# A change to a kernel

A Trainium2 kernel in raw Bass. Each change is traced through the code before it is run; then its result is given, and at the end why.

## The inputs

From the reference program:

~~~python
D_MODEL = 1024
BATCH = 1
SEQ = 128
DEPTH = 2
DEC_BATCH = 1
DEC_SEQ = 512
PAST_LEN = 128
GRID_W = 64
N_BRANCH = 4
BR_W = 256
MLA_H = 4
MLA_NOPE = 64
MLA_ROPE = 32
MLA_V = 64
MLA_Q_LORA = 256
MLA_KV_LORA = 128
GDN_H = 4
GDN_DK = 64
GDN_DV = 64
GDN_CHUNK = 64
SHORT_K = 3
HY_W = 256
HY_BANDS = 16
HY_EMB = 1 + 2 * HY_BANDS
HY_FH = 64
HY_SLOW_DECAY = math.log(1e-2) / 1.5
HY_FAST_DECAY = math.log(1e-2) / 0.3
DA_H = 4
DA_DK = 32
DA_DV = 64
D_FF = 4 * D_MODEL
ROPE_BASE = 10000.0
Q_BLOCK = 128
EPS = 1e-6
IN_SPLITS = (MLA_Q_LORA, MLA_KV_LORA, MLA_ROPE,
             GDN_H * GDN_DK, GDN_H * GDN_DK, GDN_H * GDN_DV, GDN_H * GDN_DV, 2 * GDN_H, 2 * GDN_H,
             3 * HY_W,
             DA_H * 2 * DA_DK, DA_H * 2 * DA_DK, DA_H * DA_DV,
             N_BRANCH * D_MODEL)
kernel_name = 'hybrid_diffusion_prefix_trunk'
~~~

The reference program's inputs, by name, type and shape:

~~~text
x_prompt: float32 [1, 128, 1024]
x_sample: float32 [1, 512, 1024]
cache_mla_ckv: float32 [1, 2, 128, 128]
cache_mla_kpe: float32 [1, 2, 128, 32]
cache_diff_k: float32 [1, 2, 128, 4, 2, 32]
cache_diff_v: float32 [1, 2, 128, 4, 64]
state_gdn: float32 [1, 2, 2, 4, 64, 64]
c: float32 [1, 1024]
c_ctx: float32 [1024]
w_ada: float32 [2, 1024, 6144]
b_ada: float32 [2, 6144]
norm_mix_w: float32 [2, 1024]
norm_mlp_w: float32 [2, 1024]
w_in: float32 [2, 1024, 7088]
mla_q_norm_w: float32 [2, 256]
mla_w_uq: float32 [2, 256, 384]
mla_kv_norm_w: float32 [2, 128]
mla_w_ukv: float32 [2, 128, 512]
gdn_conv_w: float32 [2, 3, 768]
gdn_a_log: float32 [2, 2, 4]
gdn_dt_bias: float32 [2, 2, 4]
gdn_norm_w: float32 [2, 64]
hy_conv_w: float32 [2, 3, 768]
hy_conv_b: float32 [2, 768]
hy_f_w1: float32 [2, 33, 64]
hy_f_b1: float32 [2, 64]
hy_f_w2: float32 [2, 64, 64]
hy_f_b2: float32 [2, 64]
hy_f_w3: float32 [2, 64, 512]
hy_f_freq: float32 [2, 64]
hy_d: float32 [2, 256]
da_lq1: float32 [2, 32]
da_lk1: float32 [2, 32]
da_lq2: float32 [2, 32]
da_lk2: float32 [2, 32]
da_norm_w: float32 [2, 64]
w_branch: float32 [2, 4, 256, 1024]
w_out: float32 [2, 1024, 1024]
mlp_w1: float32 [2, 1024, 4096]
mlp_w2: float32 [2, 4096, 1024]
final_norm_w: float32 [1024]
~~~

## The kernel

This version passes the check below. Parts that the changes do not touch are left out, as marked.

~~~python
import math
from contextlib import ExitStack
import numpy as np
import concourse.bass as bass
from concourse import mybir
F32 = mybir.dt.float32
F32R = mybir.dt.float32r
ALU = mybir.AluOpType
ACT = mybir.ActivationFunctionType
AX = mybir.AxisListType
P = 128
D = 1024
KC = D // P
DEPTH = 2
LAT, CTX = 512, 128
T = LAT + CTX
NT = T // P
SEGS = ((0, LAT), (LAT, T))
HALF = T // 2
KEYS = LAT + 128 + CTX
H = 4
GRID_W = 64
EPS = 1e-6
BANDS = 16
RING = 4
N_EARLY, N_LATE = 16, 32
LANDING = (0, 6, 11, 14, 16)
N_ADA = N_EARLY + N_LATE
N_WIN, N_GATE, N_OUT = 24, 32, 8
GROUPS = 4
N_GROUP = 2 * KC + N_EARLY // GROUPS
BRANCHES = (1, 2, 0, 3)
N_FLOW = 22
PACK = 4
N_TURN = N_LATE + N_EARLY // PACK
B_GATE = N_WIN
B_OUT = B_GATE + N_GATE + N_LATE
B_MLP = B_OUT + N_OUT
N_BLOCKS = B_MLP + GROUPS * N_GROUP
PER_SLOT = N_BLOCKS // RING
def mlp_at(q):
    return B_MLP + q + (q + 2) // 4
# ... lines 43 to 56 stand in the diff
    return g * GROUP_PAIRS if g else WHOLE
def is_first(p):
    return p == first_pair(p // GROUP_PAIRS)
def order_of_highs():
    order = [(0, j) for j in range(2 * WHOLE)]
    for g in range(GROUPS):
        for p in range(first_pair(g), (g + 1) * GROUP_PAIRS):
            order += [(p, n) for n in (FIRST_HIGHS if is_first(p) else NEXT_HIGHS)]
        order += [(g, KC + m) for m in range(KC)]
    return {key: W_MLP + n + 1 for n, key in enumerate(order)}
HIGH_AT = order_of_highs()
CV = LAT + CTX + 2
PAD = CV + 2
def tok_cols(t):
    return t * P if t < NT - 1 else LAT + 2
def layout(fields):
    at, out = 0, {}
    for name, width in fields:
        out[name] = (at, width)
        at += width
    return out, at
PAR, PAR_W = layout([
    ("bada", 48), ("nmix", 8), ("nmlp", 8), ("wab", KC * 32), ("uq", 2 * 384), ("ukv", 512), ("w1", 64), ("w2", 64), ("w3", 512),
    ("ckv_c", 128), ("kpe_c", 128), ("dk_c", 256), ("dv_c", 256), ("s0", 256),
    ("lam", 128), ("danw", 1), ("alog", 8), ("dtb", 8),
    ("qn", 2), ("kvn", 1), ("gcw", 18), ("gnw", 1), ("hcw", 18), ("hcb", 6), ("hb1", 1), ("hb2", 1),
    ("hfr", 1), ("hyd", 2), ("lamc", 2)])
CON, CON_W = layout([
    ("eps", 1), ("eps4", 1), ("sel", 8), ("ones", 128), ("ident", 128), ("blk", 128), ("tri", 256), ("maskt", 256), ("identc", 64), ("negidc", 64),
    ("lvlc", 6 * 128), ("rot", 128), ("cos", LAT), ("sin", LAT), ("wf", 5), ("alt", 1), ("altrow", LAT), ("pick", 16),
    ("fin", 8)])
CON_FIRST = CON["ident"][0]
PAR_FIRST = PAR["wab"][0]
QUART = LAT // 2
DFT, DFT_W = layout([("ce", 2 * 2 * QUART), ("co", 2 * 2 * QUART), ("ci", 2 * 2 * QUART), ("csp", 2 * CTX), ("win", NT * 512), ("z", T)])
TWO_PI_HI = 6.28125
TWO_PI_LO = 2 * math.pi - TWO_PI_HI
ROUND = 12582912.0
DVE_LINKS = 238
ACT_LINKS = 23
class Signal:
    def __init__(self, sem, per_layer, base=0, unit=1):
        self.sem, self.per_layer, self.base, self.unit = sem, per_layer, base, unit
    def nth(self, l, n):
        return self.sem, (l * self.per_layer + (self.base + n)) * self.unit
class Chain:
    def __init__(self, eng, sem, per_layer):
        self.eng, self.sem, self.per_layer, self.n, self.l = eng, sem, per_layer, 0, 0
# ... lines 105 to 108 left out
def trunk(nc, ins, outs, links):
    ctx = ExitStack()
    with ctx:
# ... lines 112 to 143 left out
        z_high = sbr("z_high", [P, KC, T])
        z_low = sbr("z_low", [P, KC, T])
        flow = sb("flow", [P, 2 * T])
        flow_high = sbr("flow_rest", [P, FLOW - 2 * T])
        w_high = sbr("w_high", [P, 2, KC, P])
        w_low = sbr("w_low", [P, 2, KC, P])
# ... lines 150 to 227 left out
        ks = flat_bout(3)[:, 512:1024].rearrange("p (d h v) -> p d h v", d=2, h=4)
# ... lines 229 to 284 left out
        block_done = signal("block_done", N_BLOCKS, RING + N_EARLY)
# ... lines 286 to 413 left out
        op_sum = signal("weight_quadrants_summed", 4 * (PAIRS - WHOLE))
        op_low_in = signal("quadrant_operand_low_ready", 6 * (PAIRS - WHOLE))
        prod_done = signal("quadrant_product_ps", 7 * (PAIRS - WHOLE))
        quad_in = signal("quadrant_sums_taken", 5 * (PAIRS - WHOLE))
        hid_relu = signal("hid_relu_and_first_products_kept", 2 * WHOLE + 4 * (PAIRS - WHOLE))
        hid_square = signal("hid_square", 32)
        hid_high = signal("hid_high", 32)
        hid_ready = signal("hid_ready", 32)
# ... lines 422 to 432 left out
        def low_no(g, q):
            before = (2 * WHOLE + KC + (g - 1) * KC) if g else 0
            return W_MLP + before + (q if q < 2 * WHOLE and g == 0 else q - KC + (0 if g else 2 * WHOLE)) + 1
        def block_low(l, g, q):
            return w_low_in.nth(l, low_no(g, q))
        def op_high(l, p, name):
            return w_high_in.nth(l, HIGH_AT[p, name])
        def op_low(l, p, name):
            if name == "A22":
                return block_done.nth(l, pair_at(p) + 2)
            lows = FIRST_LOWS if is_first(p) else NEXT_LOWS
            return op_low_in.nth(l, 6 * (p - WHOLE) + lows.index(name) + 1)
        def summed(l, p, name):
            return op_sum.nth(l, 4 * (p - WHOLE) + SUMS.index(name) + 1)
        def product_done(l, p, i):
            return prod_done.nth(l, 7 * (p - WHOLE) + i)
        def quadrant_in(l, p, i):
            return quad_in.nth(l, 5 * (p - WHOLE) + i)
        def relu_in(l, p, i):
            return hid_relu.nth(l, 2 * WHOLE + 4 * (p - WHOLE) + i)
        def whole_at(l, j):
            return block_done.nth(l, mlp_at(j) + 1)
        def second_at(l, g, m):
            return block_done.nth(l, mlp_at(KC + m) + g * N_GROUP + 1)
# ... lines 457 to 465 left out
        def op_slots(p, name):
            if name == "S1":
                return of_512(con_high[:, at_s1:at_s1 + 512]), of_512(con_high[:, at_s1 + 512:at_s1 + 1024])
            if name == "S2":
                return of_512(flow_high[:, 0:512]), of_512(flow_high[:, 512:1024])
            if name == "S3":
                return ring_low[:, 0:2, KC:KC + 2, :], ring_low[:, 2:4, KC:KC + 2, :]
            if name == "A22" and p % 2 == 0:
                at = at_t + KC * HALF
                return of_512(par_high[:, at:at + 512]), of_512(con_high[:, at_s1 + 1024:at_s1 + 1536])
            b, k = {"A11": (0, 0), "A12": (0, 4), "A22": (1, 0), "S4": (1, 4)}[name]
            return quad4(w_high[:, b, k:k + 4]), quad4(w_low[:, b, k:k + 4])
        def sum_slot(name):
            if name == "S1":
                return of_512(con[:, at_s1 + 512:at_s1 + 1024])
            if name == "S2":
                return of_512(arena[:, 2 * KC * T + 2 * T + 512:2 * KC * T + 2 * T + 1024])
            if name == "S3":
# ... lines 484 to 505 left out
        T_ORDER = (2, 1, 3, 4)
# ... lines 507 to 541 left out
        def dense_banks(b):
            return psD[:, b, :].rearrange("p (s n) -> p s n", s=2)
# ... lines 544 to 550 left out
        def _(sp):
# ... lines 552 to 554 left out
            def load(l, place, dram, at, subs, more=0):
                sp.wait_ge(block_done.sem, l * N_BLOCKS + more + (N_EARLY + place + 1))
# ... lines 557 to 592 left out
        def _(pool):
# ... lines 594 to 596 left out
            held(pool, block_done.sem, RING + LANDING[-2])
# ... lines 598 to 600 left out
            def low_part(l, n, slot, ready=None):
                pool.wait_ge(*(ready or w_high_in.nth(l, n + 1)))
                step = 2 if l == 0 and n < 2 else KC
                for k in range(0, KC, step):
                    last = g.tensor_tensor(w_low[:, n % 2, k:k + step], ring[:, slot, k:k + step, :],
                                           w_high[:, n % 2, k:k + step].bitcast(F32), ALU.subtract)
# ... lines 607 to 612 left out
            for l in range(DEPTH):
                held(pool, *residual.nth(l, 0))
                held(pool, *block_done.nth(l, 0))
# ... lines 616 to 655 left out
                def scan_keys(n):
# ... lines 657 to 659 left out
                    for d in range(2):
                        kt = ktok[:, tiles_of(s)[d]].rearrange("p (h v) -> p h v", h=H)
                        last = g.tensor_tensor(ks[:, d], kt,
# ... lines 663 to 761 left out
                for g_ in range(GROUPS):
                    for j in (*range(0 if g_ else 2 * WHOLE), *range(KC, 2 * KC)):
# ... lines 764 to 768 left out
        def _(pe):
            mm = nc.tensor.matmul
            def split_part(out, par_, k, w_, x_, first=False, final=False):
                for s in range(2):
                    last = mm(out[:, s, 0:HALF], w_[:, par_, k, :], x_[:, k, s * HALF:(s + 1) * HALF], start=first,
                              stop=final)
                return last
            def split_tile(out, par_, k, x_high, x_low):
                for w_, x_ in ((w_high, x_high), (w_high, x_low), (w_low, x_high)):
                    for s in range(2):
                        last = mm(out[:, s, 0:HALF], w_[:, par_, k, :],
                                  x_[:, k, s * HALF:(s + 1) * HALF], start=k == 0 and x_ is x_high and w_ is w_high,
                                  stop=k == KC - 1 and w_ is w_low)
                return last
            def dense_split(out, par_, x_high, x_low, low_ready, ready=None):
                for k in range(KC):
                    if ready:
                        pe.wait_ge(*ready(k))
                    split_part(out, par_, k, w_high, x_high, k == 0)
                    split_part(out, par_, k, w_high, x_low)
                pe.wait_ge(*low_ready)
                for k in range(KC):
                    last = split_part(out, par_, k, w_low, x_high, False, k == KC - 1)
                last.then_inc(block_done.sem, 1)
# ... lines 793 to 825 left out
            def first_blocks(l, which):
                n = W_MLP if which else 0
                for kk in range(0, KC, 2):
                    for b in range(2):
# ... lines 830 to 833 left out
                        for k in (kk, kk + 1):
                            if b == 0:
                                pe.wait_ge(*h_high_in.nth(l, which * KC + k + 1))
                            split_part(dense_banks(b), b, k, w_high, h_high, k == 0)
                            split_part(dense_banks(b), b, k, w_low, h_high)
                for b in range(2):
                    for k in range(KC):
# ... lines 841 to 844 left out
                        last = split_part(dense_banks(b), b, k, w_high, h_low, False, k == KC - 1)
                    last.then_inc(block_done.sem, 1)
            def win_block(l, n):
                pe.wait_ge(*w_high_in.nth(l, n + 1))
                pe.wait_ge(*dense_out.nth(l, n - 1))
                dense_split(dense_banks(n % 2), n % 2, h_high, h_low, w_low_in.nth(l, n + 1))
            for _ in range(RING):
                pe.nop().then_inc(block_done.sem, 1)
# ... lines 853 to 952 left out
            def gdn(l):
# ... lines 954 to 1152 left out
                def outputs(s):
# ... lines 1154 to 1169 left out
                    if s != 3:
                        pe.wait_ge(*ks_in.nth(l, s + 1 if s < 3 else 4))
                        for d in range(2):
                            for q in range(2):
                                last = mm(free_bank[:, (d * 2 + q) * P:(d * 2 + q + 1) * P],
                                          ks[:, d, 2 * q:2 * q + 2].rearrange("p h v -> p (h v)"),
                                          vn[:, d, 2 * q:2 * q + 2].rearrange("p h v -> p (h v)"), start=True, stop=True)
                    last.then_inc(o_ps.sem, 1)
                tail_parts = [(w_high, k, src) for k in range(KC) for src in (h_high, h_low)]
                tail_parts += [(w_low, k, h_high) for k in range(KC)]
                def projection_parts(a, b):
# ... lines 1181 to 1185 left out
                    for n in range(a, b):
                        w_, k, src = tail_parts[n]
                        last = split_part(aux_banks(1), 0, k, w_, src, n == 0, n == 3 * KC - 1)
                    if b == 3 * KC:
                        last.then_inc(block_done.sem, 1)
# ... lines 1191 to 1290 left out
            def projected(l, i, out):
# ... lines 1292 to 1302 left out
                last.then_inc(block_done.sem, 2)
            def gate_part(l, q):
# ... lines 1305 to 1312 left out
                if c < 4:
                    for k in (2 * c, 2 * c + 1):
                        split_tile(dense_banks(1), i % 2, k, h_high, h_low)
# ... lines 1316 to 1469 left out
            def merge(l):
                pe.wait_ge(*pv_in.nth(l, U))
                for i in range(N_FLOW, N_GATE):
# ... lines 1473 to 1476 left out
                    for k in range(KC):
                        if i == N_FLOW and k == KC // 2:
                            diff_sum(l)
                        split_tile(dense_banks(b), b, k, h_high, h_low)
# ... lines 1481 to 1487 left out
            def out_proj(l):
                for m in range(KC):
# ... lines 1490 to 1494 left out
                    dense_split(aux_banks(m % 2), m % 2, z_high, z_low, w_low_in.nth(l, W_OUT + m + 1),
                                (lambda k: merged_ready.nth(l, k + 1)) if m == 0 else None)
            def quadrant_pair(l, p, early=None):
                def product(i, out, name, b_high, b_low, fresh):
                    w_, rest = op_slots(p, name)
                    pe.wait_ge(*op_high(l, p, name))
                    for k in range(4):
                        for n, src in enumerate((b_high, b_low)):
                            mm(out, w_[:, k // 2, k % 2], src[:, k], start=fresh and k == 0 and n == 0, stop=False,
                               skip_group_check=True)
                    pe.wait_ge(*op_low(l, p, name))
                    for k in range(4):
                        last = mm(out, rest[:, k // 2, k % 2], b_high[:, k], start=False, stop=k == 3,
                                  skip_group_check=True)
                    last.then_inc(prod_done.sem, 1)
                def part(r, c):
                    return b_quadrant(h_high, r, c), b_quadrant(h_low, r, c)
                def total(i):
                    if p == WHOLE:
                        pe.wait_ge(*h_high_in.nth(l, 2 * KC + T_ORDER.index(i) + 1))
                        pe.wait_ge(*h_split.nth(l, 2 * KC + T_ORDER.index(i) + 1))
                    return t_high(i), t_low(i)
                g = p // GROUP_PAIRS
                if p == WHOLE:
                    pe.wait_ge(*hid_relu.nth(l, 2 * WHOLE - 1))
                elif is_first(p):
                    pe.wait_ge(*residual.nth(l, KC + (g - 1) * KC + 7))
                else:
                    pe.wait_ge(*relu_in(l, p - 1, 2))
                product(1, q_x, "A11", *part(0, 0), True)
                product(2, q_y, "S2", *total(2), True)
                if p == WHOLE:
                    pe.wait_ge(*hid_relu.nth(l, 2 * WHOLE))
                elif is_first(p):
                    pe.wait_ge(*residual.nth(l, KC + (g - 1) * KC + 8))
                else:
                    pe.wait_ge(*quadrant_in(l, p - 1, 4))
                product(3, q_q, "S1", *total(1), True)
                if not is_first(p):
                    pe.wait_ge(*quadrant_in(l, p - 1, 5))
                product(4, q_r, "S3", *total(3), True)
                if early is not None:
                    pe.wait_ge(*op_low(l, p, "A22"))
                    early()
                pe.wait_ge(*quadrant_in(l, p, 1))
                product(5, q_x, "A12", *part(1, 0), False)
                pe.wait_ge(*quadrant_in(l, p, 2))
# ... lines 1542 to 1547 stand in the diff
                    rows_of(psA[:, 1, 0:P], ring[:, early_at(j) % RING], j, PACK).then_inc(block_done.sem, 1)
                def turn_early(j):
                    if j == PACK - 1:
                        turn_rows(l, psA[:, 0, bass.ds(g * (2 * PACK), 2 * PACK)], N_LATE, PACK, g)
                if g == 0:
                    first_blocks(l, 1)
                    early(0)
                    for j in range(2, 2 * WHOLE):
                        pe.wait_ge(*block_high(l, 0, j))
                        pe.wait_ge(*hid_relu.nth(l, j - 1))
                        dense_split(dense_banks(j % 2), j % 2, h_high, h_low, block_low(l, 0, j))
                for p in range(first_pair(g), (g + 1) * GROUP_PAIRS):
                    i = p % GROUP_PAIRS
                    quadrant_pair(l, p, (lambda: early(i // 2)) if i % 2 == 0 and (g or i) else None)
                last_pair = (g + 1) * GROUP_PAIRS - 1
                for m in range(KC):
                    pe.wait_ge(*block_high(l, g, KC + m))
                    if m < 2:
# ... lines 1566 to 1573 stand in the diff
                        turn_early(2 + m // 4)
            def mlp(l):
                for g in range(GROUPS):
                    mlp_group(l, g)
            pe.wait_ge(residual.sem, 1)
            for i in range(N_EARLY // RING):
                for j in range(RING):
                    n = i * RING + j
                    if n in LANDING:
                        pe.wait_ge(ring_in[LANDING.index(n)].sem, 16)
                    rows_of(psA[:, i, 0:P], first_weights[:, n * KC:(n + 1) * KC], j, PACK).then_inc(block_done.sem, 1)
                    if i == 1 and j == 1:
                        pe.wait_ge(const_in.sem, 16)
                        first_norm_sum()
            for i in range(N_EARLY // RING):
                pe.wait_ge(first_rows_in.sem, i + 2)
                mm(psA[:, 0, 2 * PACK * i:2 * PACK * (i + 1)], first_rows[:, i * P:(i + 1) * P], c_("sel"), start=True,
                   stop=True).then_inc(turned_ps.sem, 1)
            for l in range(DEPTH):
                hyena(l)
                pe.wait_ge(*hy_done.nth(l, 1))
                gdn(l)
                for n in range(16, 18):
                    win_block(l, n)
                mla(l)
                attention(l)
                merge(l)
                out_proj(l)
                pe.wait_ge(*mod_ready.nth(l, 2))
                norm_sum(l, 0)
                mlp(l)
                pe.wait_ge(*residual.nth(l, 39))
                norm_sum(l, 1)
        @block.scalar
        def _(act):
            a = nc.scalar.activation
            chain = Chain(act, act_chain.sem, links[1])
            def evac(l, n, dst):
                act.wait_ge(*block_done.nth(l, n + 1))
                a(halves(dst), dense_banks(n % 2)[:, :, 0:HALF], ACT.Copy).then_inc(dense_out.sem, 1)
            def evac_apart(l, n, lat, ctx_):
                act.wait_ge(*block_done.nth(l, n + 1))
                src = dense_banks(n % 2)
# ... lines 1617 to 1627 left out
            def high_part(l, place, n, turns=0, back=2):
                j = place % RING
                act.wait_ge(ring_in[j].sem, (l * PER_SLOT + turns + (1 + place // RING + 1)) * 16)
                act.wait_ge(block_done.sem, l * N_BLOCKS + turns * RING + (RING + N_EARLY + place - back + 1))
                a(w_high[:, n % 2], ring[:, j, 0:KC, :], ACT.Copy).then_inc(w_high_in.sem, 1)
            def projection_high(l, i):
                act.wait_ge(*block_done.nth(l, B_GATE + 2 * i))
# ... lines 1635 to 1695 left out
            def gdn(l):
# ... lines 1697 to 1732 left out
                def gate_in(c):
                    act.wait_ge(*block_done.nth(l, 12 + c + 1))
                    a(halves(gz[:, c]), dense_banks(c)[:, :, 0:HALF], ACT.Copy).then_inc(dense_out.sem, 1)
# ... lines 1736 to 1801 left out
                act.wait_ge(*block_done.nth(l, 15))
# ... lines 1803 to 1816 left out
            def gate_part(l, q):
# ... lines 1818 to 1822 left out
                if c == 3:
# ... lines 1824 to 1826 left out
                    a(halves(tg_flow), dense_banks(1)[:, :, 0:HALF], ACT.Tanh, scale=0.5).then_inc(gate_act.sem, 1)
# ... lines 1828 to 1904 left out
                    a(m_q[0:96, hh], psD[0:96, hh % 2, 0:T], ACT.Copy).then_inc(mla_q_in.sem, 1)
                for hh in range(H):
                    act.wait_ge(*mla_k_ps.nth(l, hh + 1))
                    a(m_k[0:64, hh], psD[0:64, hh % 2, 0:KEYS], ACT.Copy).then_inc(mla_k_in.sem, 1)
                for n in range(3):
                    act.wait_ge(*mla_v_ps.nth(l, n + 1))
                    a(m_v[:, 2 * n:2 * n + 2], psA[:, n, :].rearrange("p (t c) -> p t c", t=2), ACT.Copy)\
                        .then_inc(mla_v_in.sem, 1)
                a(d_k[:, :, LAT:T], p_("dk_c").rearrange("p (c t) -> p c t", c=2), ACT.Copy)
                a(d_v[:, 4], p_("dv_c"), ACT.Copy)
                act.wait_ge(*lam_sum.nth(l, 1))
                a(lam_s[:, 68:70], lam_s[:, 64:66], ACT.Exp).then_inc(mla_rs.sem, 1)
                act.wait_ge(*rot_in.nth(l, 1))
                a(m_k[64:96], kpe[64:96].unsqueeze(1).to_broadcast([32, H, KEYS]), ACT.Copy)\
                    .then_inc(mla_k_in.sem, 1)
                evac(l, 22, d_vf[:, 0])
                high_part(l, B_GATE, W_GATE)
                evac(l, 23, d_vf[:, 1])
            def merge(l):
                act.wait_ge(*stored_kv.nth(l, 2))
                for i in range(N_FLOW, N_GATE):
                    high_part(l, B_GATE + 2 * (i + 1), W_GATE + i + 1, 0, 4)
                    projection_high(l, i)
                    if i == N_FLOW:
                        diff_root(l)
                    act.wait_ge(*gate_ps.nth(l, i + 1))
                    if i >= N_FLOW + 2:
                        act.wait_ge(*proj_used.nth(l, i - 1))
                    a(halves(tg[:, i % 2]), dense_banks(i % 2)[:, :, 0:HALF], ACT.Tanh, scale=0.5).then_inc(gate_act.sem, 1)
            def mlp_high(l, q, g):
                if q in (KC, KC + 1):
                    act.wait_ge(*product_done(l, (g + 1) * GROUP_PAIRS - 1, 7 if q > KC else 5))
                    back = 1
                else:
                    back = 2 if q < 2 else mlp_at(q) - mlp_at(q - 2)
                high_part(l, mlp_at(q), W_MLP + q, g * (N_GROUP // RING), back)
            def operand_high(l, p, name):
                if name[0] == "S":
                    act.wait_ge(*summed(l, p, name))
                    src = sum_slot(name)
                else:
                    place = pair_at(p) + (name[1] == "2")
                    act.wait_ge(ring_in[place % RING].sem, (l * PER_SLOT + (1 + place // RING + 1)) * 16)
# ... lines 1948 to 1954 stand in the diff
                a(op_slots(p, name)[0], src, ACT.Copy).then_inc(w_high_in.sem, 1)
            def hidden_high(l, b):
                act.wait_ge(*hid_square.nth(l, b + 1))
                a(z_high[:, b % KC], hid_sq[:, b % 2], ACT.Copy).then_inc(hid_high.sem, 1)
            def hidden_square(l, b, relu):
                act.wait_ge(*relu)
                a(hid_sq[:, b % 2], hid_sq[:, b % 2], ACT.Square).then_inc(hid_square.sem, 1)
            def whole_block(l, j):
                act.wait_ge(*whole_at(l, j))
                if j >= 2:
                    act.wait_ge(*hid_ready.nth(l, j - 1))
                a(halves(hid_sq[:, j % 2]), dense_banks(j % 2)[:, :, 0:HALF], ACT.Relu).then_inc(hid_relu.sem, 1)
                hidden_square(l, j, hid_relu.nth(l, j + 1))
                hidden_high(l, j)
            def first_product(l, p):
                act.wait_ge(*product_done(l, p, 1))
                act.wait_ge(*hid_ready.nth(l, 2 * p - 1))
                a(hid_sq[:, 0, 0:HALF], q_x, ACT.Copy).then_inc(hid_relu.sem, 1)
            def upper_left(l, p):
                act.wait_ge(*product_done(l, p, 5))
                a(hid_sq[:, 0, 0:HALF], q_x, ACT.Relu).then_inc(hid_relu.sem, 1)
            def upper_right(l, p):
                act.wait_ge(*quadrant_in(l, p, 4))
                a(hid_sq[:, 0, HALF:T], hid_sq[:, 0, HALF:T], ACT.Relu).then_inc(hid_relu.sem, 1)
                hidden_square(l, 2 * p, relu_in(l, p, 3))
            def lower_half(l, p, following=None):
                act.wait_ge(*quadrant_in(l, p, 5))
                a(hid_sq[:, 1], hid_sq[:, 1], ACT.Relu).then_inc(hid_relu.sem, 1)
                hidden_square(l, 2 * p + 1, relu_in(l, p, 4))
                if following:
                    first_product(l, following)
                hidden_high(l, 2 * p + 1)
            def total_high(i):
                a(t_high(i), t_sum(i), ACT.Copy).then_inc(h_high_in.sem, 1)
            def mlp_group(l, g):
                at_end = g == GROUPS - 1
# ... lines 1991 to 2008 stand in the diff
                        lower_half(l, p - 1, p)
                    else:
                        first_product(l, p)
                    if (p + 1) % GROUP_PAIRS:
                        for name in NEXT_HIGHS[0:5]:
                            operand_high(l, p + 1, name)
                        upper_left(l, p)
                        operand_high(l, p + 1, "A12")
                        upper_right(l, p)
                        operand_high(l, p + 1, "S4")
                    else:
                        upper_left(l, p)
                        mlp_high(l, KC, g)
                        upper_right(l, p)
                        hidden_high(l, 2 * p)
                        lower_half(l, p)
                for m in range(1, KC):
                    mlp_high(l, KC + m, g)
                    if at_end and m >= 2:
                        square(l, m - 2, 8 + g * 8 + m - 1)
                if at_end:
                    nc.scalar.preload_act_table(ACT.Ln)
                    for m in (KC - 2, KC - 1):
                        square(l, m, 8 + g * 8 + m + 1)
                else:
                    for name in FIRST_HIGHS:
                        operand_high(l, first_pair(g + 1), name)
            def mlp(l):
                for g in range(GROUPS):
                    mlp_group(l, g)
            act.wait_ge(cond_in.sem, 16)
            a(cond_t[:], cond[:], ACT.Tanh, scale=0.5).then_inc(g_tanh.sem, 1)
            act.wait_ge(x_in.sem, 16)
            act.wait_ge(const_in.sem, 16)
            for c in range(KC):
                square(0, c, 0)
            for l in range(DEPTH):
                chain.l, chain.n = l, 0
                root(l, 0)
                win_high(l, 0)
                modulate(l, 0)
                act.wait_ge(const_rest_in.sem, 32)
                hyena(l)
# ... lines 2052 to 2065 left out
        def _(dve):
# ... lines 2067 to 2475 left out
            def gate_part(l, q):
# ... lines 2477 to 2480 left out
                if c == 4:
                    dve.wait_ge(*block_done.nth(l, B_GATE + 2 * i + 2))
# ... lines 2483 to 2618 left out
            def merge(l):
                for i in range(N_FLOW, N_GATE):
# ... lines 2621 to 2623 left out
                    dve.wait_ge(*block_done.nth(l, B_GATE + 2 * i + 2))
# ... lines 2625 to 2628 left out
                    link(v.tensor_tensor(x[:, d], x[:, d], mt, ALU.add))
                    if i < N_GATE - KC:
                        continue
                    link(v.tensor_copy(z_high[:, d], x[:, d]))
                    v.tensor_tensor(z_low[:, d], x[:, d], z_high[:, d].bitcast(F32), ALU.subtract)\
                        .then_inc(merged_ready.sem, 1)
                dve.wait_ge(*turned_ps.nth(l, N_LATE))
                TAIL = (N_GATE - N_FLOW) // 2
                for b, i0, n, step in ((1, 0, N_FLOW, 1), (1, N_FLOW, TAIL, 2), (0, N_FLOW + 1, TAIL, 2)):
                    rows = slice(16 + i0, 16 + i0 + (n - 1) * step + 1, step)
                    src = psD[:, b, 960 + 2 * i0:960 + 2 * (i0 + (n - 1) * step + 1)]
                    src = src.rearrange("p (j s) -> p j s", s=2)[:, 0:(n - 1) * step + 1:step]
                    last = v.tensor_tensor(mod[:, rows], src, p_("bada")[:, rows].unsqueeze(2).to_broadcast([P, n, 2]),
                                           ALU.add)
                link(last)
                v.tensor_scalar(gt_half[:], mod[:, 16:24], 0.5, None, ALU.mult)
                norm_scale(1, "nmlp").then_inc(mod_ready.sem, 1)
                dve.wait_ge(*mod_ready.nth(l, 2))
            def sum_squares(l, c, at_end):
                n = at_end * (KC - 2) + c
                dve.wait_ge(*x_squared.nth(l, (1 + at_end) * KC + c + 1))
                if c > 1:
                    dve.wait_ge(*squares_in.nth(l, n - 1))
                v.tensor_tensor(h[:, c], h[:, c], h[:, c - 1], ALU.add).then_inc(squares_in.sem, 1)
            def out_proj(l):
                for m in range(KC):
                    if m >= 2:
                        sum_squares(l, m - 1, 0)
                    dve.wait_ge(*block_done.nth(l, B_OUT + m + 1))
                    dve.wait_ge(*x_back.nth(l, m + 1))
                    add_residual(x[:, m], aux_banks(m % 2), gt_half[:, m]).then_inc(residual.sem, 1)
            def quadrant_totals(l):
                def total(i, a_, b_, after=None):
                    if after:
                        dve.wait_ge(*h_last.nth(l, 2 * KC + after))
                    v.tensor_tensor(t_sum(i), a_, b_, ALU.subtract).then_inc(h_last.sem, 1)
                def restore(to, r, c):
                    return v.tensor_tensor(restored(to), b_quadrant(h_high, r, c).bitcast(F32),
                                           b_quadrant(h_low, r, c).bitcast(F32), ALU.add)
                dve.wait_ge(*h_split.nth(l, 2 * KC))
                restore(0, 0, 0)
                link(restore(1, 0, 1))
                total(1, restored(1), restored(0))
# ... lines 2672 to 2680 stand in the diff
                v.tensor_tensor(t_low(i), t_sum(i), t_high(i).bitcast(F32), ALU.subtract).then_inc(h_split.sem, 1)
            def hidden_low(l, b):
                dve.wait_ge(*hid_high.nth(l, b + 1))
                v.tensor_tensor(z_low[:, b % KC], hid_sq[:, b % 2], z_high[:, b % KC].bitcast(F32), ALU.subtract)\
                    .then_inc(hid_ready.sem, 1)
            def weight_sum(l, p, name):
                a_, b_ = {"S1": ("A21", "A22"), "S2": ("S1", "A11"), "S3": ("A11", "A21"), "S4": ("A12", "S2")}[name]
                def operand(n):
                    return sum_slot(n) if n[0] == "S" else raw_quadrant(p, n)
                if name == "S1":
                    for place in (pair_at(p), pair_at(p) + 1):
                        dve.wait_ge(ring_in[place % RING].sem, (l * PER_SLOT + (1 + place // RING + 1)) * 16)
                else:
                    dve.wait_ge(*summed(l, p, SUMS[SUMS.index(name) - 1]))
                if not is_first(p):
                    dve.wait_ge(*product_done(l, p - 1, {"S1": 3, "S2": 2, "S3": 4, "S4": 6}[name]))
                elif name == "S4":
                    dve.wait_ge(*(second_at(l, p // GROUP_PAIRS - 1, 7) if p > WHOLE else whole_at(l, 2 * WHOLE - 1)))
                v.tensor_tensor(operand(name), operand(a_), operand(b_), ALU.add if name == "S1" else ALU.subtract)\
                    .then_inc(op_sum.sem, 1)
            def operand_low(l, p, name):
                high, low = op_slots(p, name)
                dve.wait_ge(*op_high(l, p, name))
                if name == "S2":
                    dve.wait_ge(*summed(l, p, "S4"))
                if name == "A22":
                    dve.wait_ge(*block_done.nth(l, pair_at(p)))
                src = sum_slot(name) if name[0] == "S" else raw_quadrant(p, name)
                ins = v.tensor_tensor(low, src, high.bitcast(F32), ALU.subtract)
                if name == "A22":
                    ins.then_inc(block_done.sem, 2)
                else:
                    ins.then_inc(op_low_in.sem, 1)
            def quadrant_pair(l, p):
                upper, lower = hid_sq[:, 0], hid_sq[:, 1]
                more = (p + 1) % GROUP_PAIRS
                def prepare(*names):
                    for n in names if more else ():
                        operand_low(l, p + 1, n)
                def add(*names):
                    for n in names if more else ():
# ... lines 2722 to 2729 stand in the diff
                dve.wait_ge(*product_done(l, p, 2))
                v.tensor_tensor(lower[:, 0:HALF], upper[:, 0:HALF], q_y, ALU.add).then_inc(quad_in.sem, 1)
# ... lines 2732 to 2737 stand in the diff
                v.tensor_tensor(lower[:, HALF:T], lower[:, HALF:T], q_r, ALU.add).then_inc(quad_in.sem, 1)
                add("S3")
                prepare("S1", "A12", "S3")
                dve.wait_ge(*product_done(l, p, 6))
                v.tensor_tensor(upper[:, HALF:T], lower[:, 0:HALF], q_q, ALU.add).then_inc(quad_in.sem, 1)
                add("S4")
                prepare("S2")
                dve.wait_ge(*product_done(l, p, 7))
                v.tensor_tensor(lower[:, 0:HALF], lower[:, 0:HALF], q_r, ALU.add).then_inc(quad_in.sem, 1)
                prepare("A22", "S4")
            def mlp(l):
                quadrant_totals(l)
                for g in range(GROUPS):
                    mlp_group(l, g, g == GROUPS - 1)
            def mlp_group(l, g, at_end):
                def keep_early(j):
                    dve.wait_ge(block_done.sem,
# ... lines 2755 to 2775 stand in the diff
                for p in range(first_pair(g), (g + 1) * GROUP_PAIRS):
                    quadrant_pair(l, p)
                hidden_low(l, (g + 1) * KC - 2)
                hidden_low(l, (g + 1) * KC - 1)
                for m in range(KC):
                    if at_end and m >= 2:
                        sum_squares(l, m - 1, 1)
                    following = first_pair(g + 1)
                    if m == KC - 1 and not at_end:
                        for n in SUMS[0:3]:
                            weight_sum(l, following, n)
                        for n in FIRST_LOWS[0:4]:
                            operand_low(l, following, n)
                        weight_sum(l, following, "S4")
                        operand_low(l, following, "S2")
                    dve.wait_ge(*second_at(l, g, m))
                    dve.wait_ge(*residual.nth(l, g * KC + m + 1))
                    add_residual(x[:, m], dense_banks(m % 2), mod[:, 40 + m]).then_inc(residual.sem, 1)
                    if m == 5:
                        keep_early(PACK - 1)
                if not at_end:
                    operand_low(l, following, "A22")
                    operand_low(l, following, "S4")
            v.memset(cond_pad[:], 0.0)
            v.memset(stage[:], 0.0)
            dve.wait_ge(g_tanh.sem, 1)
            v.scalar_tensor_tensor(out=cond_t[:], in0=cond_t[:], scalar=1.0, in1=cond[:], op0=ALU.add, op1=ALU.mult)\
                .then_inc(first_rows_in.sem, 1)
            dve.wait_ge(first_rows_in.sem, 1)
            v.tensor_scalar(cond_pad[:, :, 2 * PACK - 2:2 * PACK], cond_t[:], 0.5, None, ALU.mult).then_inc(residual.sem, 1)
            for c in range(1, KC):
                dve.wait_ge(*x_squared.nth(0, c + 1))
                if c > 1:
                    dve.wait_ge(squares_in.sem, c - 1)
                v.tensor_tensor(h[:, c], h[:, c], h[:, c - 1], ALU.add).then_inc(squares_in.sem, 1)
            for i in range(N_EARLY // RING):
                dve.wait_ge(block_done.sem, RING + (i + 1) * RING)
                v.tensor_copy(first_rows[:, i * P:(i + 1) * P], psA[:, i, 0:P]).then_inc(first_rows_in.sem, 1)
                if i == 1:
                    dve.wait_ge(x_in.sem, 16)
                    dve.wait_ge(*rstd_ready.nth(0, 1))
                    scale_all()
            for l in range(DEPTH):
# ... lines 2819 to 2911 left out
def lay_out(inp):
# ... lines 2913 to 2975 left out
    early = np.roll(w_ada[:, :N_EARLY], -1, axis=0)
    arrays = {"const": con, "x": xs, "cond": cond, "w_early": early, "w_late": w_ada[:, N_EARLY:], "w_in": blocks(win_cols),
# ... lines 2978 to 2998 left out
~~~

## The check

Each version is built for the chip and then run in the instruction-level simulator with its race detector on. The run must end, and the outputs must be finite and agree with the reference within bounds. A version can fail by a data race, a semaphore race, a deadlock, NaN or inf, wrong values, a read of memory that it has not written, or a refusal by the build. The simulator fills memory that was never written with NaN and refuses most reads of bytes that still belong to an earlier tile.

## Change 1, to the kernel above

~~~diff
--- before.py
+++ after.py
@@ -43,14 +43,14 @@
 def early_at(j):
     return B_MLP + 5 * j + 2
 W_GATE, W_OUT, W_MLP = N_WIN, N_WIN + N_GATE, N_WIN + N_GATE + N_OUT
-WHOLE = 2
+WHOLE = 3
 GROUP_PAIRS = KC // 2
 PAIRS = GROUPS * GROUP_PAIRS
 N_HIGH = W_MLP + 2 * WHOLE + 7 * (PAIRS - WHOLE) + GROUPS * KC
 N_LOW = W_MLP + 2 * WHOLE + GROUPS * KC
-FIRST_HIGHS = ("S1", "S2", "S3", "A11", "A12", "A22", "S4")
+FIRST_HIGHS = ("A11", "A12", "S1", "S2", "S3", "A22", "S4")
 NEXT_HIGHS = ("A11", "A22", "S1", "S2", "S3", "A12", "S4")
-FIRST_LOWS = ("S1", "S3", "A11", "A12", "S2", "S4")
+FIRST_LOWS = ("A11", "A12", "S1", "S3", "S2", "S4")
 NEXT_LOWS = ("A11", "S1", "A12", "S3", "S2", "S4")
 SUMS = ("S1", "S2", "S3", "S4")
 def first_pair(g):
@@ -1542,6 +1542,17 @@
                 product(6, q_q, "S4", *part(1, 1), False)
                 pe.wait_ge(*quadrant_in(l, p, 3))
                 product(7, q_r, "A22", *total(4), False)
+            def second_first(l, g):
+                out = dense_banks(0)
+                for ks in (range(KC - 2), range(KC - 2, KC)):
+                    for k in ks:
+                        pe.wait_ge(*hid_ready.nth(l, g * KC + k + 1))
+                        split_part(out, 0, k, w_high, z_high, k == 0)
+                        split_part(out, 0, k, w_high, z_low)
+                    pe.wait_ge(*block_low(l, g, KC))
+                    for k in ks:
+                        last = split_part(out, 0, k, w_low, z_high, False, k == KC - 1)
+                last.then_inc(block_done.sem, 1)
             def mlp_group(l, g):
                 def early(j):
                     landed(l, early_at(j), g * (N_GROUP // RING))
@@ -1566,8 +1577,10 @@
                         pe.wait_ge(*(quadrant_in(l, last_pair, 5) if m else relu_in(l, last_pair, 2)))
                     else:
                         pe.wait_ge(*residual.nth(l, KC + g * KC + m - 1))
-                    dense_split(dense_banks(m % 2), m % 2, z_high, z_low, block_low(l, g, KC + m),
-                                (lambda k: hid_ready.nth(l, g * KC + k + 1)) if m == 0 else None)
+                    if m == 0:
+                        second_first(l, g)
+                    else:
+                        dense_split(dense_banks(m % 2), m % 2, z_high, z_low, block_low(l, g, KC + m))
                     if m % 4 == 1:
                         early(2 + m // 4)
                     if m % 4 == 2:
@@ -1948,7 +1961,7 @@
                     if not is_first(p):
                         act.wait_ge(*product_done(l, p - 1, 5 if name == "A12" else 1))
                     elif p == WHOLE:
-                        act.wait_ge(*whole_at(l, 2))
+                        act.wait_ge(*whole_at(l, 2 * WHOLE - 2))
                     else:
                         act.wait_ge(*second_at(l, p // GROUP_PAIRS - 1, 6))
                     src = raw_quadrant(p, name)
@@ -1991,18 +2004,19 @@
                 if g == 0:
                     for j in range(2 * WHOLE):
                         whole_block(l, j)
-                        if j < 2:
+                        if j + 2 < 2 * WHOLE:
                             mlp_high(l, j + 2, 0)
-                        if j == 1:
+                        if j == 2:
                             act.wait_ge(*h_last.nth(l, 2 * KC + 4))
-                            for i in T_ORDER[0:2]:
-                                total_high(i)
-                        if j == 3:
-                            total_high(3)
-                        for name in {1: FIRST_HIGHS[0:3], 2: FIRST_HIGHS[3:6], 3: FIRST_HIGHS[6:7]}.get(j, ()):
-                            operand_high(l, WHOLE, name)
-                        if j == 3:
-                            total_high(4)
+                            total_high(2)
+                            total_high(1)
+                        if j == 4:
+                            for name in FIRST_HIGHS[0:5]:
+                                operand_high(l, WHOLE, name)
+                    total_high(3)
+                    for name in FIRST_HIGHS[5:7]:
+                        operand_high(l, WHOLE, name)
+                    total_high(4)
                 for p in range(first_pair(g), (g + 1) * GROUP_PAIRS):
                     if not is_first(p):
                         hidden_high(l, 2 * (p - 1))
@@ -2672,9 +2686,11 @@
                 dve.wait_ge(*h_last.nth(l, 2 * KC + 1))
                 link(restore(0, 1, 1))
                 total(3, restored(0), restored(1))
+                hidden_low(l, 0)
                 total(2, restored(0), t_sum(1))
                 dve.wait_ge(*h_last.nth(l, 2 * KC + 2))
                 link(restore(1, 1, 0))
+                hidden_low(l, 1)
                 total(4, restored(1), t_sum(2), 3)
             def total_low(l, i):
                 dve.wait_ge(*h_high_in.nth(l, 2 * KC + T_ORDER.index(i) + 1))
@@ -2722,8 +2738,6 @@
                         weight_sum(l, p + 1, n)
                 if not is_first(p):
                     hidden_low(l, 2 * p - 2)
-                prepare("A11")
-                if not is_first(p):
                     hidden_low(l, 2 * p - 1)
                 dve.wait_ge(*hid_ready.nth(l, 2 * p))
                 dve.wait_ge(*relu_in(l, p, 1))
@@ -2732,6 +2746,7 @@
                 dve.wait_ge(*quadrant_in(l, p, 1))
                 dve.wait_ge(*product_done(l, p, 3))
                 v.tensor_tensor(lower[:, HALF:T], lower[:, 0:HALF], q_q, ALU.add).then_inc(quad_in.sem, 1)
+                prepare("A11")
                 add("S1", "S2")
                 dve.wait_ge(*quadrant_in(l, p, 2))
                 dve.wait_ge(*product_done(l, p, 4))
@@ -2755,21 +2770,21 @@
                                 l * N_BLOCKS + g * N_GROUP + (RING + N_EARLY + early_at(j) + 1))
                     keep_rows(psA[:, 1, 0:P], N_LATE)
                 if g == 0:
-                    hidden_low(l, 0)
-                    hidden_low(l, 1)
+                    hidden_low(l, 2)
                     total_low(l, 2)
                     total_low(l, 1)
+                    hidden_low(l, 3)
+                    hidden_low(l, 4)
+                    operand_low(l, WHOLE, "A11")
+                    operand_low(l, WHOLE, "A12")
                     for n in SUMS[0:3]:
                         weight_sum(l, WHOLE, n)
                     operand_low(l, WHOLE, "S1")
                     operand_low(l, WHOLE, "S3")
-                    hidden_low(l, 2)
-                    operand_low(l, WHOLE, "A11")
-                    operand_low(l, WHOLE, "A12")
                     weight_sum(l, WHOLE, "S4")
                     operand_low(l, WHOLE, "S2")
                     total_low(l, 3)
-                    hidden_low(l, 3)
+                    hidden_low(l, 5)
                     total_low(l, 4)
                     operand_low(l, WHOLE, "A22")
                     operand_low(l, WHOLE, "S4")
~~~

### Trace

1. The diff's hunks in order.
- Constants: `WHOLE` 2→3. `FIRST_HIGHS` and `FIRST_LOWS` are reordered, so the semaphore counts of `w_high_in` and `op_low_in` move.
- PE `second_first`: a new routine for block m=0 of the second product, into `dense_banks(0)`. It waits on `hid_ready` and `block_low` and increments `block_done`.
- PE m loop: calls `second_first` at m=0.
- ACT `operand_high`: the wait becomes `whole_at(l, 2 * WHOLE - 2)`.
- ACT `mlp_group`, g=0: six whole blocks, with totals and operand copies rearranged.
- DVE `quadrant_totals`: `hidden_low` 0 and 1 move in here.
- DVE `quadrant_pair`: `prepare("A11")` moves behind product 3.
- DVE `mlp_group`, g=0: reordered, now with `hidden_low` 2 to 5.

2. Constants. `GROUP_PAIRS` = 4, and `first_pair(0)` = `WHOLE` = 3, so group 0 has whole blocks j=0..5 and the single pair p=3. Groups 1 to 3 start at p=4, 8, 12. `HIGH_AT` now lists six whole blocks, then pair 3 as A11, A12, S1, S2, S3, A22, S4. ACT issues FIRST_HIGHS[0:5] at j=4 and [5:7] after the loop, which is the same order. DVE's lows for pair 3 run A11, A12, S1, S3, S2, S4, which is `FIRST_LOWS`. Counts and issue order agree.

3. Places of the `block_done` stream. `mlp_at(q)` = B_MLP+q+(q+2)//4 gives offsets 0, 1, 3, 4, 5, 6, 8, 9 for q=0..7. `early_at(j)` = B_MLP+5j+2 gives 2, 7, 12, 17. A group has `N_GROUP` = 16+4 = 20 places, and each must be incremented once. `whole_at(j)` is a count of `mlp_at(j)+1`; for j=5 that is offset count 7.

4. Does w_high stay safe when pair 3 loads? `op_slots(3, "A11")` is slot 0, which block 4 read last. ACT's wait is now `whole_at(4)`, so that closes. A22 of an odd p goes to `w_high[:, 1, 0:4]`, which block 5 reads, while the wait only asks for block 4. ACT issues it after `whole_block(l, 5)`, whose first line is `act.wait_ge(*whole_at(l, j))` with j=5, so block 5 is done. S4 takes the other half of slot 1 and waits for `summed`, whose DVE side waits `whole_at(l, 2 * WHOLE - 1)` = block 5.

5. Do ACT and DVE cross in the prologue? ACT block 2 needs `hid_ready` 1, from `hidden_low(l, 0)` in `quadrant_totals`. ACT at j=2 waits for `h_last` 4. DVE gets there after `hidden_low(l, 1)`, which needs ACT's block 1 only. Block 3 needs `hid_ready` 2, given. Block 4 needs 3, from `hidden_low(l, 2)`. ACT then copies A11 and A12 and waits for S1 to S3; DVE reaches the three sums after `hidden_low(l, 4)`, whose `hid_high` comes in `whole_block(l, 4)`, before those copies. Block 5 needs `hid_ready` 4, given. No cycle among these.

6. Who produces each `block_done` increment of group 0 on PE? `first_blocks(l, 1)` gives offsets 0 and 1. `early(0)` gives offset 2. The loop `for j in range(2, 2 * WHOLE)` gives j=2, 3, 4, 5: offsets 3, 4, 5, 6. The count after this is 7. The next place is offset 7, which belongs to `early(1)`.

7. Where is `early(1)` called? The only route is `quadrant_pair(l, p, (lambda: early(i // 2)) if i % 2 == 0 and (g or i) else None)`. Before the change p ran over 2 and 3, and i=2 gave `early(1)`. Now p is 3 only, i = 3, `i % 2` is 1, and `early` is None. The whole-block loop calls no early row product, and the m loop calls only `early(2 + m // 4)`, at m=1 and m=5, hence 2 and 3. So in group 0 `early(1)` is never issued. The increment for offset 7 is missing, and row 1 of that packed early product is missing too.

8. Does anything need that count before the kernel could continue? Near its end DVE's g=0 prologue has `operand_low(l, WHOLE, "A22")`, which does `dve.wait_ge(*block_done.nth(l, pair_at(p)))` and only then increments `block_done` by 2. The definition of `pair_at` is left out. The printed uses fix its meaning: operands come from ring places `pair_at(p)` and `pair_at(p)+1`, and A22's low is ready at `pair_at(p) + 2`. In the passing version pair 2 has places 5 and 6, and its `early` (place 7) is called after waiting for count 7. That puts pair 3 at q=6, 7, places 8 and 9. The wait therefore asks for offset count 8, and the count stands at 7.

9. Can another increment lift it? DVE's own +2 comes behind the wait. PE's pair products increment `prod_done`, not `block_done`. PE runs products 1 to 4 of pair 3, then meets `pe.wait_ge(*quadrant_in(l, p, 1))`. That increment comes from DVE's `quadrant_pair(l, 3)`, which stands after the blocked `operand_low`. PE's next `block_done` increment is in `second_first`, after product 7. ACT and Pool print no increment of this semaphore in the MLP. DVE waits for PE's missing row product, and PE waits for DVE.

10. Is that point reached? DVE's earlier waits: `weight_sum` S1 needs ring places 8 and 9 landed. The printed refill wait `N_EARLY + place + 1` asks place 9 for offset count 6, met after block 4. S4 asks `whole_at(5)`, offset count 7, met. `total_low(4)` needs ACT's `total_high(4)`, which follows the S4 copy; its sum is done. So DVE arrives at A22 in layer 0, and nothing in the schedule lets it past.

11. Remaining places. `second_first` at m=0 issues high parts of k=0..5, waits `block_low`, then low parts; start at k=0 and stop at k=7 are each given once per half, and every k's `hid_ready` is waited for before reading. `prepare("A11")` behind product 3 keeps `NEXT_LOWS` order, since `prepare("S1", "A12", "S3")` comes later. No earlier fault was seen there; the helper for `restored` is left out.

12. Weighing. The whole-block count went from four to six without giving `early(1)` a new call site. The lost increment leaves `block_done` one short on every schedule. The forecast is that DVE stops at A22's wait and PE at product 5 of pair 3: a deadlock in layer 0's MLP. The missing early row would also spoil values, but the kernel does not get that far.

Verdict before the run: it deadlocks (chance of passing: 3 in 100).

### Result

The version deadlocked.

~~~text
DeadlockException: Deadlock detected!
simulate(): machine quiescent with 18 timeline(s) still parked — deadlock:
  core 0 I-1436: parked on SemWait { wait: SyncWait { sync_type: semaphore, id: 237, ant_name: Some("w_high_ready"), wait_mode: sem_ge_imm, wait_value: Some(78), wait_reg: None }, receive_overhead_ns: 35 }
  core 0 I-24561: parked on SemWait { wait: SyncWait { sync_type: semaphore, id: 243, ant_name: Some("quadrant_product_ps"), wait_mode: sem_ge_imm, wait_value: Some(5), wait_reg: None }, receive_overhead_ns: 8 }
[cut]
~~~

## Trying a fix

Step 7 found it: group 0 never calls `early(1)`. `quadrant_product_ps` at least 5 matches `upper_left` for pair 3; `w_high_ready` at least 78 is block `KC`'s copy behind it (64 + 14), likely Pool's wait. The message is cut. The row must supply offset 7 before pair 3.

~~~diff
--- before.py
+++ after.py
@@ -1568,4 +1568,5 @@
                         pe.wait_ge(*hid_relu.nth(l, j - 1))
                         dense_split(dense_banks(j % 2), j % 2, h_high, h_low, block_low(l, 0, j))
+                    early(1)
                 for p in range(first_pair(g), (g + 1) * GROUP_PAIRS):
                     i = p % GROUP_PAIRS
~~~

Whole block 5 brings the count to 7 and `early(1)` to 8, so the A22 low passes and lifts it to 10, which `mlp_high` for `KC` needs. Place 7 is refilled from count 4, so its landing depends on nothing later. The row sum in `psA[:, 1, 0:P]` already spanned whole blocks and pairs. The remaining risk is a hidden overlap: `hidden_low(l, 0)` now writes `z_low` while `restored`, whose place is left out, is still in use. Chance of passing: 82 in 100.

The patched version passed the check.

The run confirms that the row product after block 5 ends the deadlock and that `z_low` and `restored` do not clash in the simulator; the patched version was not run on a chip. It cures the fault and gives up no part of the change. The call is right for `WHOLE = 3`; with 2, pair 2 would issue it again. No other printed place needs mending, and no run tested the other hunks alone.

## Why change 1 failed

The deciding rule comes from the code: a wait cannot pass when an increment that it counts is never issued and every other increment that could make up the count stands behind that wait. Before the change, pair 2 of group 0 had i=2, so `early(1)` ran after that pair's A22 low and ahead of the wait for pair 3's. The Trainium skill's page on debugging hangs lists unsatisfiable semaphore waits as a cause, so a chip would hang too (not run).

The trace in hindsight. The forecast of a deadlock was right. The printed part of the message shows neither DVE's wait at A22 nor PE's wait before product 5; those two follow from the code. Steps 6 to 9 decided it, and they hold. Recounted: places 0, 1, 3, 4, 5, 6, 8, 9 for q=0..7, early places 2, 7, 12, 17, and the refill wait for place 9 at offset count 6 all hold. Step 8 rested on the left-out `pair_at`, inferred from printed uses; the pass agrees with it. Step 12's second harm, the missing early row, is removed in the patched version by the same `early(1)`. The pass also settles the prologue order of step 5, and the use of `restored` that step 11 left open, for the simulator.

To carry over. When a constant changes how many iterations of a loop run, list every side call made under a condition on the loop index and every place of the shared counting semaphore, and check that each place still has exactly one issuer, and that this issuer does not depend on a wait that counts the place.
